# A change to a kernel

A Trainium2 kernel in Tile for eight cores. Each change is traced through the code before it is run; then its result is given, and at the end why.

## The inputs

From the reference program:

~~~python
D_MODEL = 1024
BATCH = 1
SEQ = 512
DEPTH = 2
CONV_WIDTH = 3
A_WIDTH = D_MODEL // 2
A_HEADS = 8
B_WIDTH = D_MODEL // 2
POOL_WINDOWS = (2, 4, 8, 16)
N_POOL_GROUPS = len(POOL_WINDOWS)
POOL_GROUP = B_WIDTH // N_POOL_GROUPS
EVEN_IN = 3 * A_WIDTH + B_WIDTH
HEAD_DIM = 64
N_HEADS = D_MODEL // HEAD_DIM
DILATED_PAIRS = ((128, 1), (512, 4), (2048, 16))
N_REL_BUCKETS = 32
REL_MAX_DISTANCE = 2048
D_FF = 2816
EPS = 1e-6
MASK_VALUE = -1e30
N_EVEN = (DEPTH + 1) // 2
N_ODD = DEPTH // 2
kernel_name = "hybrid_conv_pool_dilated_attn_trunk"
_drawn_inputs = setup_float32
def setup_float32(seed: int = 0) -> dict:
    key = jax.random.key(0)
    ks = jax.random.split(key, 20)
    f32 = jnp.float32
    def nrm(k, shape, scale):
        return jax.random.normal(k, shape, f32) * scale
    return {
        "x": nrm(ks[0], (BATCH, SEQ, D_MODEL), 1.0),
        "rel_bias": nrm(ks[1], (N_REL_BUCKETS, N_HEADS), 0.5),
        "even_norm": 1.0 + nrm(ks[2], (N_EVEN, D_MODEL), 0.02),
        "even_w_in": nrm(ks[3], (N_EVEN, D_MODEL, EVEN_IN), D_MODEL ** -0.5),
        "even_conv_w": nrm(ks[4], (N_EVEN, CONV_WIDTH, A_WIDTH), CONV_WIDTH ** -0.5),
        "even_pool_w": nrm(ks[5], (N_EVEN, N_POOL_GROUPS, POOL_GROUP, POOL_GROUP), POOL_GROUP ** -0.5),
        "even_pool_scale": 1.0 + nrm(ks[6], (N_EVEN, B_WIDTH), 0.02),
        "even_w_out": nrm(ks[7], (N_EVEN, D_MODEL, D_MODEL), D_MODEL ** -0.5),
        "odd_norm": 1.0 + nrm(ks[8], (N_ODD, D_MODEL), 0.02),
        "odd_w_qkv": nrm(ks[9], (N_ODD, D_MODEL, 3 * D_MODEL), D_MODEL ** -0.5),
        "odd_q_norm": 1.0 + nrm(ks[10], (N_ODD, HEAD_DIM), 0.02),
        "odd_k_norm": 1.0 + nrm(ks[11], (N_ODD, HEAD_DIM), 0.02),
        "odd_w_o": nrm(ks[12], (N_ODD, D_MODEL, D_MODEL), D_MODEL ** -0.5),
        "ffn_norm": 1.0 + nrm(ks[13], (DEPTH, D_MODEL), 0.02),
        "ffn_w_up": nrm(ks[14], (DEPTH, D_MODEL, 2 * D_FF), D_MODEL ** -0.5),
        "ffn_conv_w": nrm(ks[15], (DEPTH, CONV_WIDTH, 2 * D_FF), CONV_WIDTH ** -0.5),
        "ffn_conv_b": nrm(ks[16], (DEPTH, 2 * D_FF), 0.02),
        "ffn_w_down": nrm(ks[17], (DEPTH, D_FF, D_MODEL), D_FF ** -0.5),
    }
def setup_float32(seed=0):
    import zlib
    import numpy as np
    out = dict(_drawn_inputs(seed))
    spreads = {}
    factors = {'even_pool_scale': 5.192,
     'odd_norm': 8.0,
     'odd_q_norm': 8.0,
     'odd_k_norm': 8.0,
     'ffn_norm': 3.309,
     'ffn_conv_b': 3.44}
    for name, (base, spread) in spreads.items():
        noise = np.random.default_rng([zlib.crc32(name.encode()), seed]).standard_normal(out[name].shape)
        drawn = base * np.exp(spread * noise) if base else spread * noise
        out[name] = __import__('jax').numpy.asarray(drawn.astype(out[name].dtype))
    for name, factor in factors.items():
        out[name] = (out[name] * factor).astype(out[name].dtype)
    return out
def setup_inputs():
    return {k: jnp.asarray(v).astype(jnp.bfloat16) for k, v in setup_float32(0).items()}
~~~

## The kernel

This version passes the check below. Parts that the changes do not touch are left out, as marked.

~~~python
import math
from contextlib import ExitStack
import numpy as np
from concourse import mybir
import concourse.bass as bass
from concourse.masks import make_identity
G8 = [list(range(8))]
BF = mybir.dt.bfloat16
F16 = mybir.dt.float16
F32 = mybir.dt.float32
ACTF = mybir.ActivationFunctionType
ALU = mybir.AluOpType
S = 512
NC = 4
T = 128
EPS = 1e-6
ALL = ("core_a", "core_b", "hbm")
def input_shard_spec():
# ... lines 19 to 24 stand in the diff
        "ffn_w_down": (None, ALL, None),
        "even_conv_w": (None, None, ALL),
    }
def _bucket(d):
    d = np.asarray(d)
    f = np.maximum(d, 1).astype(np.float32)
    large = 16 + (np.log(f / np.float32(16)) / np.float32(math.log(2048 / 16)) * np.float32(16)).astype(np.int32)
    large = np.minimum(large, 31)
    return np.where(d < 16, d, large)
def _rel_consts():
    e = np.arange(640)
    d = 511 - e
    mult = ((d >= 0) & (d <= 128)).astype(np.float64) + ((d >= 0) & (d % 4 == 0)) + ((d >= 0) & (d % 16 == 0))
    ok = (d >= 0) & (mult > 0)
    add = np.where(ok, np.log(np.maximum(mult, 1.0)), -1e30).astype(np.float32)
# ... lines 40 to 51 left out
        band = ((j - i >= 0) & (j - i < k)).astype(np.float32)
        t[c, :, 0:128] = band / np.minimum(j + 1, k) - (i == j)
        t[c, :, 128:256] = band / k - (i == j)
        t[c, :, 256:384] = (j + 128 - i < k) / np.float32(k)
    return t
class Bank:
    def __init__(self):
        self.uses = 0
        self.phys = None
class Op:
    __slots__ = ("gate", "chunk", "stage", "table", "alts", "dur", "eng", "preds", "succs", "banks", "dma", "lat", "prio", "path", "done", "left", "idx")
# ... lines 63 to 77 stand in the diff
        o.alts, o.dur, o.eng, o.dma, o.lat = [(eng, dur, fn), *alt], dur, eng, dma, lat
        o.idx, o.succs, o.banks, o.done = len(self.ops), [], [], None
        preds = set()
        for k in r:
            if k in self.lastw:
                preds.add(self.lastw[k])
        for k in w:
            if k in self.lastw:
                preds.add(self.lastw[k])
            preds.update(self.reads.get(k, ()))
        for k in r:
            self.reads.setdefault(k, []).append(o.idx)
        for k in w:
            self.lastw[k] = o.idx
            self.reads[k] = []
        for b in {k for k in (*r, *w) if isinstance(k, Bank)}:
            b.uses += 1
            o.banks.append(b)
        preds.discard(o.idx)
        o.preds = preds
        for p in preds:
            self.ops[p].succs.append(o.idx)
        self.ops.append(o)
    def run(self):
# ... lines 102 to 111 left out
        free = {e: 0.0 for e in self.LAT}
        dma_free = 0.0
        table = None
        banks = [[0.0, i] for i in range(len(self.physical))]
        while ready:
            best = None
            for o in ready:
                need = sum(b.phys is None for b in o.banks)
                if need > len(banks):
                    continue
                t0 = sorted(banks)[need - 1][0] if need else 0.0
                pick = None
                for a in o.alts:
                    e = a[0]
                    t = max(t0, free[e])
                    for p in o.preds:
                        q = ops[p]
                        t = max(t, q.done - (self.LAT[e] - self.SELF[e] if q.eng == e and not q.dma else 0.0))
# ... lines 130 to 136 stand in the diff
                key = (round(pick[0] / 0.06), -o.prio - (self.BOOST if o.banks and not need else 0.0), o.idx)
                if best is None or key < best[0]:
                    best = (key, pick[0], o, pick[1])
            _, t, o, (eng, dur, fn) = best
            ready.remove(o)
            for b in o.banks:
                if b.phys is None:
# ... lines 144 to 150 stand in the diff
            free[eng] = t + dur
            end = t + dur
            if o.dma:
                dma_free = max(dma_free, end + (0.4 if eng == "P" else 0.55)) + o.dma
                end = dma_free
            o.done = end + o.lat + self.LAT[eng]
            for b in o.banks:
                b.uses -= 1
                if b.uses == 0:
                    banks.append([o.done, b.phys])
            fn()
# ... lines 162 to 165 left out
        assert all(o.done is not None for o in ops)
# ... lines 167 to 175 left out
        plan = Planner(banks[:7])
        _record(nc, tc, ins, outs, cp, dp, stack, plan, banks[7])
def _record(nc, tc, ins, outs, cp, dp, stack, plan, spare):
    V, A, P, PE, SP = nc.vector, nc.scalar, nc.gpsimd, nc.tensor, nc.sync
    eng_obj = {"V": V, "A": A, "P": P, "SP": SP}
    out = outs[0]
    ins = {k: v.ap() if hasattr(v, "ap") and callable(getattr(v, "ap")) else v[tuple(slice(None) for _ in v.shape)] for k, v in ins.items()}
    x = ins["x"][0]
    pid = SP.partition_id()
# ... lines 185 to 189 left out
    def ps(b):
        return plan.physical[b.phys]
    def load(dst, src, w, kb, r=(), eng="SP"):
        plan(eng, 0.5, lambda: eng_obj[eng].dma_start(out=dst(), in_=src()), r=r, w=[w], dma=kb / 345.0, lat=0.8)
    def mm(n, fn, r, w, cnt=1):
        plan("PE", cnt * 0.067 * max(n, 64) / 128, fn, r=r, w=w)
    def evac(n, dst, src, r, w, scaled=None):
        kw = {} if scaled is None else {"scale": scaled}
        fa = lambda: A.activation(dst, src(), ACTF.Copy, **kw)
        if scaled is None:
            fv = lambda: V.tensor_copy(out=dst, in_=src())
        else:
            fv = lambda: V.tensor_scalar(out=dst, in0=src(), scalar1=scaled, scalar2=None, op0=ALU.mult)
        plan("A", 0.055 + n / 1200 + (0.11 if scaled is not None else 0.0), fa, r, w,
             alt=[("V", 0.07 + n / 960 + (0.06 if scaled is not None else 0.0), fv)])
    def tt(n, out_, in0, in1, op, r, w):
        plan("V", 0.07 + n / 1920, lambda: V.tensor_tensor(out=out_(), in0=in0(), in1=in1(), op=op), r, w,
# ... lines 207 to 226 stand in the diff
    wo = T_([128, 1024], BF, "wo")
    oh = T_([32, 640], F16, "oh")
    addt = T_([2, 640], F32, "addt")
    rb = T_([32, 2], BF, "rb")
    idb = T_([128, 128], BF, "idb")
    idh = T_([128, 128], F16, "idh")
    ones = T_([128, 128], F16, "ones")
    onesb = T_([128, 1], BF, "onesb")
# ... lines 235 to 241 stand in the diff
    fw = [T_([128, 24], F32, f"fw{l}") for l in range(2)]
    fexp = [T_([128, 2, 6, 128], F16, f"fexp{l}") for l in range(2)]
    xres = T_([128, S], F32, "xres")
    jf = T_([128, 128], F32, "jf")
    ttab = [T_([128, 512], F32, f"ttab{h}") for h in range(2)]
    ra = [[T_([128, 8, T], F16, f"ra{s}_{c}") for c in range(NC)] for s in range(4)]
    xgs = [[T_([128, 8, T], F16, f"xg{s}_{c}") for c in range(NC)] for s in range(3)]
    stss = [[T_([128, 8, 1], F32, f"sts{s}_{c}") for c in range(NC)] for s in range(3)]
    ogs = [T_([128, 8, T], BF, f"og{c}") for c in range(NC)]
    tdr = dp.tile([2, 640], F32, name="tdr")
    def col(i):
        return pc[:, i:i + 1]
    _tmp = {}
    def tmp(shape, dt, name, i, n=2):
        k = (name, i % n)
# ... lines 257 to 263 stand in the diff
        sem = sems.pop()
        def go():
            inc = cc.remote_dma_broadcast_einops(dst, src, remote_sem=sem, rearrange="R p S f -> S p R f")
            cc.wait_inc(sem, inc, acquire=[dst])
        plan("P", 0.1, go, r=r, w=[w], dma=0.73, lat=0.22)
    def all_gather(dst, src, r, w, d=0.73):
        sem = sems.pop()
        def go():
# ... lines 272 to 297 stand in the diff
    row(rows[10:11, :], ins["odd_norm"], 4, "P")
    for i, nm in ((11, "odd_q_norm"), (12, "odd_k_norm")):
        g = ins[nm]
# ... lines 301 to 314 stand in the diff
             ("crow", l), 8, r=["crow"])
    load(lambda: crow[12:16, 0:352],
         lambda: ins["ffn_conv_b"].rearrange("l (h c f) -> l h c f", h=2, c=8)[:, :, bass.ds(pid, 1), :].rearrange("l h c f -> l h (c f)"),
         ("crow", 2), 8, r=["crow"])
    for l in range(2):
        plan("P", 0.4, lambda l=l: P.memset(wu[l][:, :, :, 352:384], 0.0), w=[("wupad", l)])
    def load_ffn(l):
        sv = ins["ffn_w_up"][l].rearrange("(k p) (h c f) -> p k h c f", p=128, h=2, c=8)
        for h in range(2):
            for kk in range(4):
                dst = wu[l][:, kk * 2:kk * 2 + 2, h, 0:352]
                sl = sv[:, kk * 2:kk * 2 + 2, h]
                yield dst, (lambda sl=sl: sl[:, :, bass.ds(pid, 1), :].rearrange("p k c f -> p k (c f)")), ("wu", l, h, kk), 180
# ... lines 328 to 339 stand in the diff
            for kk in range(2):
                gated(wqkv[:, kk * 4:kk * 4 + 4, j, :], lambda j=j, kk=kk: qv[:, kk * 4:kk * 4 + 4, j, bass.ds(pid, 1), :].rearrange("p k c f -> p k (c f)"),
                      ("wqkv", j, kk), 256, after=("vb", 0, 0, 0))
        gated(wo[:], lambda: ins["odd_w_o"][0], "wo", 256, after=("vb", 0, 0, 0))
    b = Bank()
# ... lines 345 to 357 stand in the diff
    for hf in range(2):
        b = Bank()
        mm(512, lambda b=b, hf=hf: PE.matmul(ps(b)[64:128, :], pwt[:], wog[:, hf * 512:hf * 512 + 512], start=True, stop=True), ["pwt", "wog"], [b])
        evac(512, wm[64:128, hf * 512:hf * 512 + 512], lambda b=b: ps(b)[64:128, :], [b], [("wmb", hf)])
    b = Bank()
    for t in range(3):
        mm(16, lambda b=b, t=t: PE.matmul(ps(b)[:, t * 16:t * 16 + 16], crow[:, t * 128:t * 128 + 128], idb[:16, :16], start=True, stop=True),
           ["crow", "idb", ("crow", 0), ("crow", 1), ("crow", 2)], [b])
    for l in range(2):
        for h in range(2):
            def fwc(b=b, l=l, h=h):
                wv = fw[l][:, h * 12:h * 12 + 12].rearrange("p (t w) -> p t w", w=4)
                cvv = ps(b)[:, 0:48].rearrange("p (t r) -> p t r", r=16)
                V.tensor_scalar(out=wv[:, :, 0:3], in0=cvv[:, :, l * 6 + h:l * 6 + h + 5:2], scalar1=1.0, scalar2=None, op0=ALU.mult)
                V.tensor_scalar(out=wv[:, :, 3:4], in0=cvv[:, :, 12 + l * 2 + h:13 + l * 2 + h], scalar1=1.0, scalar2=None, op0=ALU.mult)
            plan("V", 0.15, fwc, [b], [("fw", l, h)])
        for tap in range(2):
            for h in range(2):
                io = lambda l=l, tap=tap, h=h: (fexp[l][:, tap, h * 3:h * 3 + 3], fw[l][:].rearrange("p (t w) -> p t w", w=4)[:, h * 3:h * 3 + 3, tap].unsqueeze(2).to_broadcast([128, 3, 128]))
                plan("P", 0.42, lambda io=io: P.tensor_copy(out=io()[0], in_=io()[1]), [("fw", l, h)], [("fexp", l, tap, h)],
                     alt=[("A", 0.41, lambda io=io: A.activation(io()[0], io()[1], ACTF.Copy))])
    b = Bank()
# ... lines 380 to 386 stand in the diff
        load(lambda: addt[:], lambda: add_d[:], "addt", 5)
        load(lambda: rb[:], lambda: ins["rel_bias"].rearrange("b (c h) -> b c h", h=2)[:, bass.ds(pid, 1), :].rearrange("b c h -> b (c h)"), "rb", 4)
        load(lambda: jf[:], lambda: flip_d[:], "jf", 64)
        for lo, hi in ((0, 512), (512, 640)):
            b = Bank()
            mm((hi - lo), lambda b=b, lo=lo, hi=hi: PE.matmul(ps(b)[0:2, 0:hi - lo], rb[:], oh[:, lo:hi], start=True, stop=True), ["rb", "oh"], [b])
            plan("V", 0.6, lambda b=b, lo=lo, hi=hi: V.tensor_tensor(out=addt[:, lo:hi], in0=ps(b)[0:2, 0:hi - lo], in1=addt[:, lo:hi], op=ALU.add), [b], ["addt"])
        load(lambda: tdr[:], lambda: addt[:], "tdr", 5, r=["addt"])
        for h in range(2):
            tr_, kt = tmp([128, 512], F32, "sn", h)
# ... lines 397 to 404 stand in the diff
            evac(512, part[:, hf * 4:hf * 4 + 4, :], lambda hf=hf: ps(halves[hf])[:].rearrange("p (m t) -> p m t", m=4), [halves[hf]], [(kp, hf)])
        r_ = ra[s][c]
# ... lines 407 to 419 stand in the diff
            def total():
                for k in range(8):
                    PE.matmul(ps(bs)[:, 0:T], idh[:], r_[:, k, :], start=(k == 0), stop=(k == 7))
            mm(128, total, [("ra", s, c), "idh"], [bs], cnt=8)
            plan("V", 0.2, lambda: V.tensor_tensor(out=xr, in0=xr, in1=ps(bs)[:, 0:T], op=ALU.add), [bs], [kx])
        pay, kpay = tmp([128, T], F16, f"pay", c)
        plan("V", 0.2, lambda: V.tensor_scalar(out=pay[:], in0=xr, scalar1=col(gcol), scalar2=None, op0=ALU.mult), [kx, "pc"], [kpay],
             alt=[("A", 0.3, lambda: A.activation(pay[:], xr, ACTF.Copy, scale=col(gcol)))])
        xg = xgs[s][c]
        kg = ("xg", s, c)
        all_gather(xg[:], pay[:], kpay, kg)
        sq, ks = tmp([128, T], BF, "sq", c)
        plan("A", 0.2, lambda: A.activation(sq[:], xr, ACTF.Square), [kx], [ks])
        b = Bank()
        mm(1, lambda: PE.matmul(ps(b)[:, 0:1], sq[:], onesb[:], start=True, stop=True), [ks, "onesb"], [b])
        st, kst = tmp([128, 1], F32, "st", c)
        plan("V", 0.07, lambda: V.tensor_scalar(out=st[:], in0=ps(b)[:, 0:1], scalar1=EPS / 8, scalar2=None, op0=ALU.add), [b], [kst])
# ... lines 437 to 441 left out
        plan("P", 0.5, lambda: P.tensor_tensor(out=rstd[:], in0=ms[:], in1=nhalf[:, 0:1], op=ALU.pow), [kms, "nhalf"], [kr])
        if not need_bc:
            ex, kex = tmp([128, 1], F32, "ex", c, 4)
            plan("V", 0.07, lambda: V.tensor_scalar(out=ex[:], in0=ms[:], scalar1=EPS, scalar2=None, op0=ALU.mult), [kms], [kex])
        if not need_bc:
            return (xg, kg), (ex, kex), (rstd, kr)
        dg, kd = tmp([128, 128], F16, "dg", c)
        plan("V", 0.16, lambda: V.tensor_scalar(out=dg[:], in0=idh[:], scalar1=rstd[:], scalar2=None, op0=ALU.mult), [kr, "idh"], [kd])
        b2 = Bank()
        mm(128, lambda: PE.matmul(ps(b2)[:, 0:T], ones[:], dg[:], start=True, stop=True), [kd, "ones"], [b2])
        rbc, kb = tmp([128, T], F16, f"rbc{s}", c, 4)
        evac(128, rbc[:], lambda: ps(b2)[:, 0:T], [b2], [kb])
        return (xg, kg), (rbc, kb)
    def last(c, xr, kx, r_, kp):
        b = Bank()
        mm(512, lambda: PE.matmul(ps(b)[:, 0:T], xr, idf[:], start=True, stop=False), [kx, "idf", (kp, 0), (kp, 1)], [b])
        def total():
# ... lines 459 to 464 stand in the diff
        all_gather(og[:], ft[:], kt, ("og", c))
        load(lambda: out[0, c * T:(c + 1) * T, :], lambda: og[:].rearrange("p r f -> p (r f)"), ("out", c), 256, r=[("og", c)])
    def project(ws, rk):
        halves = []
        for hf in range(2):
            d = Bank()
            def go(d=d, hf=hf):
                for m in range(4):
                    f0 = (hf * 4 + m) * 128
                    for i, (w, r) in enumerate(ws):
                        PE.matmul(ps(d)[:, m * T:(m + 1) * T], w[:, f0:f0 + 128], r, start=(i == 0), stop=(i == len(ws) - 1))
            mm(128, go, rk, [d], cnt=4 * len(ws))
            halves.append(d)
        return halves
    zb = T_([64, 2 + S], F16, "zb")
    plan("V", 0.06, lambda: V.memset(zb[:, 0:2], 0.0), w=[("zb", -1)])
    Y = T_([128, S], F16, "Y")
    pt = T_([128, NC, 64], F16, "pt")
# ... lines 483 to 526 stand in the diff
            if c:
                PE.matmul(ps(po)[64:128, 0:T], pt[:, c - 1, :], wt[:, 256:384], start=True, stop=False)
            PE.matmul(ps(po)[64:128, 0:T], pt[:, c, :], wt[:, 128:256] if c else wt[:, 0:128], start=(c == 0), stop=True)
        mm(128, pool, [("pt", c), ("pt", c - 1), "wt"], [po], cnt=2)
        evac(128, Y[64:128, t0:t0 + T], lambda: ps(po)[64:128, 0:T], [po], [("Yb", c)])
        hs, kh = tmp([64, T], F16, "hs", c)
        evac(128, hs[:], lambda: ps(pj)[0:64, 0:T], [pj], [kh])
        plan("V", 0.2, lambda: V.tensor_tensor(out=zb[:, 2 + t0:2 + t0 + T], in0=ps(pj)[64:128, 0:T], in1=hs[:], op=ALU.mult), [pj, kh], [("zb", c)])
        y, ky = tmp([64, T], F16, "y", c)
        plan("V", 0.16, lambda: V.tensor_scalar(out=y[:], in0=zb[:, 2 + t0:2 + t0 + T], scalar1=pc[0:64, 15:16], scalar2=None, op0=ALU.mult), [("zb", c), "pc"], [ky])
        plan("V", 0.26, lambda: V.scalar_tensor_tensor(out=y[:], in0=zb[:, 1 + t0:1 + t0 + T], scalar=pc[0:64, 14:15], in1=y[:], op0=ALU.mult, op1=ALU.add), [("zb", c), ("zb", c - 1), "pc"], [ky])
        plan("V", 0.26, lambda: V.scalar_tensor_tensor(out=y[:], in0=zb[:, t0:t0 + T], scalar=pc[0:64, 13:14], in1=y[:], op0=ALU.mult, op1=ALU.add), [("zb", c), ("zb", c - 1), "pc"], [ky])
        plan("V", 0.2, lambda: V.tensor_tensor(out=Y[0:64, t0:t0 + T], in0=ps(pj)[0:64, T:2 * T], in1=y[:], op=ALU.mult), [pj, ky], [("Ya", c)])
        halves = project([(wm[:], Y[:, t0:t0 + T])], [("Ya", c), ("Yb", c), "wma", ("wmb", 0), ("wmb", 1)])
        nxt.append(finish(0, c, halves, 8, True))
    def ffn_chunk(l, s, c, cur, gcol, need_bc):
        t0 = c * T
        (xg, kg), (rbc, kb) = cur
        vb = lambda: big[f"vb{l}"]
        if c == 0:
# ... lines 547 to 553 stand in the diff
        for h in range(2):
            b = Bank()
            hs = slice(h * 3, h * 3 + 3)
            for m in range(3):
                def go(b=b, h=h, m=m):
# ... lines 559 to 566 stand in the diff
            for m in range(h * 3, h * 3 + 3):
                plan("A", 0.387, lambda m=m: A.activation(acc[:, m, :], vb()[:, m, 2 + t0:2 + t0 + T], ACTF.Identity, scale=fw[l][:, m * 4 + 2:m * 4 + 3], bias=fw[l][:, m * 4 + 3:m * 4 + 4]),
                     [("vb", l, h, c), ("fw", l, h)], [(ka, m)],
                     alt=[("V", 0.17, lambda m=m: V.tensor_scalar(out=acc[:, m, :], in0=vb()[:, m, 2 + t0:2 + t0 + T], scalar1=fw[l][:, m * 4 + 2:m * 4 + 3], scalar2=fw[l][:, m * 4 + 3:m * 4 + 4], op0=ALU.mult, op1=ALU.add))])
            am = [(ka, m) for m in range(h * 3, h * 3 + 3)]
            tt(384, lambda hs=hs: t1[:, hs, :], lambda hs=hs: vb()[:, hs, 1 + t0:1 + t0 + T], lambda hs=hs: fexp[l][:, 1, hs], ALU.mult, [*rv, ("fexp", l, 1, h)], [(k1, h)])
            tt(384, lambda hs=hs: t1[:, hs, :], lambda hs=hs: t1[:, hs, :], lambda hs=hs: t2[:, hs, :], ALU.add, [(k2, h)], [(k1, h)])
            tt(384, lambda hs=hs: acc[:, hs, :], lambda hs=hs: acc[:, hs, :], lambda hs=hs: t1[:, hs, :], ALU.add, [(k1, h)], am)
        th, kt = tmp([128, 3, T], F16, "th", c)
        g_, u_ = [(ka, m) for m in range(3)], [(ka, m) for m in range(3, 6)]
        plan("A", 0.45, lambda: A.activation(th[:], acc[:, 0:3, :], ACTF.Silu), g_, [kt], table="silu")
        hb, kh = tmp([128, 3, T], F16, "hb", c)
        tt(384, lambda: hb[:], lambda: th[:], lambda: acc[:, 3:6, :], ALU.mult, [kt, *u_], [kh])
        halves = project([(wd[l][0:kp, kt_, :], hb[0:kp, kt_, :]) for kt_, kp in ((0, 128), (1, 128), (2, 96))], [kh, *(("wd", l, t) for t in range(3))])
        return finish(s, c, halves, gcol, need_bc)
    kT = T_([128, S], F16, "kT")
    vt = T_([128, NC, 128], F16, "vt")
    def attention(c, cur):
        t0 = c * T
# ... lines 586 to 588 left out
        for k4 in range(2):
            def go(k4=k4):
                for k in range(k4 * 4, k4 * 4 + 4):
                    PE.matmul(ps(qp)[:, 0:384], xg[:, k, :], wqkv[:, k].rearrange("p j f -> p (j f)"), start=(k == 0), stop=(k == 7))
            mm(384, go, [kg, *(("wqkv", j, k4) for j in range(3))], [qp], cnt=4)
        sq, ksq = tmp([128, 256], F32, "sqq", c)
        plan("A", 0.3, lambda: A.activation(sq[:], ps(qp)[:, 0:256], ACTF.Square), [qp], [ksq])
        s4, k4_ = tmp([128, 4], F32, "sum4", c)
        plan("V", 0.33, lambda: V.reduce_sum(out=s4[:], in_=sq[:].rearrange("p (a b) -> p a b", a=4), axis=mybir.AxisListType.X), [ksq], [k4_])
        plan("V", 0.13, lambda: V.tensor_scalar(out=s4[:], in0=s4[:], scalar1=1.0 / 64, scalar2=ex[:], op0=ALU.mult, op1=ALU.add), [kex], [k4_])
        r4, kr4 = tmp([128, 4], F32, "r4", c)
        plan("P", 1.0, lambda: P.tensor_tensor(out=r4[:], in0=s4[:], in1=nhalf[:], op=ALU.pow), [k4_, "nhalf"], [kr4])
        qk, kqk = tmp([128, 4, 64], F16, "qk", c)
        plan("V", 0.35, lambda: V.tensor_tensor(out=qk[:], in0=ps(qp)[:, 0:256].rearrange("p (a b) -> p a b", a=4), in1=r4[:].unsqueeze(2).to_broadcast([128, 4, 64]), op=ALU.mult), [qp, kr4], [kqk])
        evac(128, vt[:, c, :], lambda: ps(qp)[:, 256:384], [qp, kr], [("vt", c)], scaled=rstd[:])
        tp_ = Bank()
        for j in range(2):
            mm(128, lambda j=j: PE.matmul(ps(tp_)[:, j * T:(j + 1) * T], qk[:, 2 * j:2 * j + 2, :].rearrange("p a b -> p (a b)"), idh[:], start=True, stop=True), [kqk, "idh"], [tp_])
        qT, kqT = tmp([128, T], F16, "qT", c)
        evac(128, qT[:], lambda: ps(tp_)[:, 0:T], [tp_], [kqT])
        evac(128, kT[:, t0:t0 + T], lambda: ps(tp_)[:, T:2 * T], [tp_, "gqk"], [("kT", c)], scaled=gqk[:])
        op_ = Bank()
        for h in range(2):
            hp = slice(h * 64, h * 64 + 64)
            sp_ = Bank()
            mm(n, lambda hp=hp, sp_=sp_: PE.matmul(ps(sp_)[:, 0:n], qT[hp, :], kT[hp, 0:n], start=True, stop=True), [kqT, *(("kT", j) for j in range(c + 1))], [sp_])
# ... lines 615 to 621 stand in the diff
            rd, krd = tmp([128, 1], F32, "rd", h)
            plan("V", 0.08, lambda rd=rd, den=den: V.reciprocal(out=rd[:], in_=den[:]), [kden], [krd])
            dg, kdg = tmp([128, 128], F16, "dga", h)
            plan("V", 0.16, lambda dg=dg, rd=rd: V.tensor_scalar(out=dg[:], in0=idh[:], scalar1=rd[:], scalar2=None, op0=ALU.mult), [krd, "idh"], [kdg])
            tb = Bank()
            def tps(tb=tb, p_=p_, dg=dg):
                for j in range(c + 1):
                    PE.matmul(ps(tb)[:, j * T:(j + 1) * T], p_[:, j * T:(j + 1) * T], dg[:], start=True, stop=True)
            mm(128, tps, [kp_, kdg], [tb], cnt=c + 1)
            pT, kpT = tmp([128, 512], F16, "pT", h)
            evac(n, pT[:, 0:n], lambda tb=tb: ps(tb)[:, 0:n], [tb], [kpT])
            def pv(hp=hp, pT=pT):
                for j in range(c + 1):
                    PE.matmul(ps(op_)[hp, 0:T], vt[:, j, hp], pT[:, j * T:(j + 1) * T], start=(j == 0), stop=(j == c))
            mm(128, pv, [kpT, *(("vt", j) for j in range(c + 1))], [op_], cnt=c + 1)
        oT, koT = tmp([128, T], F16, "oT", c)
# ... lines 638 to 647 stand in the diff
        plan.chunk, plan.stage = c, 1
        cur.append(ffn_chunk(0, 1, c, nxt[c], 10, False))
    plan.chunk = None
    load_attention()
    nxt = cur
    cur = []
    for c in range(NC):
        plan.chunk, plan.stage = c, 2
        cur.append(attention(c, nxt[c]))
    plan.chunk = None
    for item in load_ffn(1):
        gated(*item, after=("vt", 0))
    for c in range(NC):
# ... lines 661 to 664 stand in the diff
~~~

## The check

Each version is built for the chip and then run in the instruction-level simulator with its race detector on. The run must end, and the outputs must be finite and agree with the reference within bounds. A version can fail by a data race, a semaphore race, a deadlock, NaN or inf, wrong values, a read of memory that it has not written, or a refusal by the build. The simulator fills memory that was never written with NaN and refuses most reads of bytes that still belong to an earlier tile. Tile gives a tile its slot at its first write; tiles of one tag take their slots in the order in which the code first writes them, while other ready work may be reordered; a deadlock over slots is found when the kernel is built.

## Change 1, to the kernel above

~~~diff
--- before.py
+++ after.py
@@ -19,6 +19,7 @@
     return {
         "even_pool_w": (None, ("core_a", "core_b"), "hbm", None),
         "even_pool_scale": (None, ("core_a", "core_b")),
+        "even_norm": (None, ALL),
         "odd_norm": (None, ALL),
         "odd_w_o": (None, ALL, None),
         "ffn_norm": (None, ALL),
@@ -63,15 +64,14 @@
 class Planner:
     LAT = {"PE": 0.2, "V": 0.13, "A": 0.15, "P": 0.08, "SP": 0.1}
     SKEW = (0.0, 0.0, 0.0, 2.0)
-    GATE = 0.3
     LOAD = 1.3
-    BIAS = {}
+    BIAS = {'P': 0.2, 'V': 0.15}
     BOOST = 0.0
     SELF = {"PE": 0.0, "V": 0.13, "A": 0.13, "P": 0.05, "SP": 0.0}
     def __init__(self, banks):
         self.chunk, self.stage = None, 0
         self.ops, self.lastw, self.reads, self.physical, self.filler = [], {}, {}, banks, None
-    def __call__(self, eng, dur, fn, r=(), w=(), dma=0.0, lat=0.0, alt=(), gate=False, table=None):
+    def __call__(self, eng, dur, fn, r=(), w=(), dma=0.0, lat=0.0, alt=(), gate=None, table=None):
         o = Op()
         o.table = table
         o.gate, o.chunk, o.stage = gate, self.chunk, self.stage
@@ -130,7 +130,7 @@
                     if e == "A" and o.table not in (None, table):
                         t = max(t, free[e] + self.LOAD)
                     if o.gate:
-                        t = max(t, dma_free - self.GATE)
+                        t = max(t, dma_free - o.gate)
                     f = t + a[1] + self.BIAS.get(e, 0.0)
                     if pick is None or f < pick[2]:
                         pick = (t, a, f)
@@ -144,7 +144,9 @@
                     banks.sort()
                     b.phys = banks.pop(0)[1]
             if eng == "PE":
-                for _ in range(int((t - max(free[eng], 0.6)) * 0.6 / (0.43 if t < 7.0 else 0.27))):
+                idle = t - max(free[eng], 2.6)
+                dur += 0.06 if idle > 0.05 else 0.0
+                for _ in range(int(idle * 0.9 / 0.213) if t < 6.5 else int(idle * 0.8 / 0.133)):
                     self.filler()
             o.eng = eng
             table = o.table if eng == "A" and o.table else table
@@ -207,20 +209,21 @@
              alt=[("P", 0.1 + n / 490, lambda: P.tensor_tensor(out=out_(), in0=in0(), in1=in1(), op=op))])
     def T_(shape, dt, name):
         return cp.tile(shape, dt, name=name)
-    xt = [T_([128, 1024], BF, f"xt{c}") for c in range(NC)]
+    xns = [T_([128, 8, T], F16, f"xn{c}") for c in range(NC)]
+    sts0 = [T_([128, 8, 1], F32, f"sts0_{c}") for c in range(NC)]
     big = {}
-    big["wi_raw"] = cp.tile([128, 8, 4, 64], BF, name="wi_raw", tag="vb")
+    big["wi_raw"] = T_([128, 8, 4, 64], BF, "wi_raw")
     rows = T_([32, 128], BF, "rows")
-    rown = T_([8, 128], BF, "rown")
+    rown = T_([1, 128], BF, "rown")
     crow = T_([16, 384], BF, "crow")
     xo = T_([128, NC, 128], BF, "xo")
     pw = T_([64, 128], BF, "pw")
     wog = T_([128, 1024], BF, "wog")
     woa = T_([64, 1024], BF, "woa")
     wt = T_([128, 384], F16, "wt")
-    warm = T_([128, 512], BF, "warm")
+    warm = T_([128, 256], BF, "warm")
     idf = T_([128, 128], F32, "idf")
-    pcb = T_([128, 8], BF, "pcb")
+    gown = T_([128, 1], F32, "gown")
     wu = [T_([128, 8, 2, 384], BF, f"wu{l}") for l in range(2)]
     wd = [T_([128, 3, 1024], BF, f"wd{l}") for l in range(2)]
     wqkv = T_([128, 8, 3, 128], BF, "wqkv")
@@ -235,7 +238,6 @@
     nhalf = T_([128, 4], F32, "nhalf")
     dmy = T_([128, 1], F32, "dmy")
     pc = T_([128, 32], F32, "pc")
-    wi = T_([128, 8, 256], F16, "wi")
     gqk = T_([128, 1], F32, "gqk")
     wm = T_([128, 1024], F16, "wm")
     pwt = T_([128, 64], F16, "pwt")
@@ -257,7 +259,7 @@
         if k not in _tmp:
             _tmp[k] = T_(shape, dt, f"{name}_{i % n}")
         return _tmp[k], k
-    every = [t[:] for grp in (*ra, *xgs, *stss, ogs) for t in grp]
+    every = [t[:] for grp in (*ra, *xgs, *stss, ogs, xns, sts0) for t in grp]
     cc = stack.enter_context(tc.collective(replica_groups=G8, shared_outs=every, sems=len(every)))
     sems = list(cc.sems)
     def all_to_all(dst, src, r, w):
@@ -272,26 +274,25 @@
             inc = cc.remote_dma_broadcast_einops(dst, src, remote_sem=sem, repeat="R p f -> S p R f")
             cc.wait_inc(sem, inc, acquire=[dst])
         plan("P", 0.1, go, r=[r], w=[w], dma=d, lat=0.22)
-    plan("V", 0.3, lambda: V.memset(warm[:], 1.0), w=["warm"])
     plan("V", 0.1, lambda: V.memset(rows[:], 0.0), w=["rows"])
     plan("V", 0.06, lambda: V.memset(nhalf[:], -0.5), w=["nhalf"])
     plan("A", 1.4, lambda: A.activation(dmy[:], nhalf[:, 0:1], ACTF.Silu), r=["nhalf"], w=["dmy"], table="silu")
-    plan.filler = lambda: PE.matmul(spare[:], warm[:, 0:128], warm[:], start=True, stop=True)
-    plan("PE", 0.43, plan.filler, r=["warm"], w=["spare"])
+    plan.filler = lambda: PE.matmul(spare[:, 0:256], warm[:, 0:128], warm[:], start=True, stop=True)
     plan("V", 0.21, lambda: V.memset(crow[:], 0.0), w=["crow"])
     plan("P", 1.0, lambda: make_identity(nc, idb[:]), w=["idb"])
     plan("V", 0.1, lambda: V.tensor_copy(out=idh[:], in_=idb[:]), r=["idb"], w=["idh"])
     plan("V", 0.1, lambda: V.memset(ones[:], 1.0), w=["ones"])
     plan("V", 0.06, lambda: V.memset(onesb[:], 1.0 / 1024), w=["onesb"])
     plan("V", 0.2, lambda: V.tensor_copy(out=idf[:], in_=idb[:]), r=["idb"], w=["idf"])
-    load(lambda: xt[0][:], lambda: x[0:128, :], ("xt", 0), 256)
+    for c in range(NC):
+        load(lambda c=c: xo[:, c, :], lambda c=c: x[c * T:(c + 1) * T, :].rearrange("p (r f) -> p r f", f=128)[:, bass.ds(pid, 1), :].rearrange("p r f -> p (r f)"), ("xo", c), 64)
     wi_v = ins["even_w_in"][0].rearrange("(k p) (j c f) -> p k j c f", p=128, j=4, c=8)
     for dst, j in ((0, 0), (1, 2), (2, 1), (3, 3)):
         load(lambda dst=dst: big["wi_raw"][:, :, dst, :],
              lambda j=j: wi_v[:, :, j, bass.ds(pid, 1), :].rearrange("p k c f -> p k (c f)"), ("wi_raw", dst), 256)
     def row(dst, src, i, eng):
         load(lambda: dst, lambda: src, ("row", i), 4, r=["rows"], eng=eng)
-    row(rown[:], ins["even_norm"][0].rearrange("(k f) -> k f", f=128), 0, "A")
+    row(rown[:], ins["even_norm"], 0, "A")
     row(rows[13:16, 0:64], ins["even_conv_w"][0], 1, "A")
     row(rows[16:17, :], ins["even_pool_scale"], 2, "A")
     row(rows[8:10, :], ins["ffn_norm"], 3, "P")
@@ -301,14 +302,11 @@
         row(rows[i:i + 1, :].rearrange("o (h f) -> o h f", h=2), bass.AP(g.tensor, g.offset, [[1, 1], [0, 2], [1, 64]]), i - 6, "P")
     nrow = 7
     rowkeys = [("row", i) for i in range(1, nrow)]
-    for c in range(1, NC):
-        load(lambda c=c: xt[c][:], lambda c=c: x[c * T:(c + 1) * T, :], ("xt", c), 256)
     load(lambda: pw[:], lambda: ins["even_pool_w"][0, 0], "pw", 16)
     w_out = ins["even_w_out"][0]
     load(lambda: wog[:], lambda: w_out[bass.ds((pid // 2) * 128 + 512, 128), :], "wog", 256)
     load(lambda: woa[:], lambda: w_out[bass.ds(pid * 64, 64), :], "woa", 128)
     load(lambda: wt[:], lambda: pool_d[bass.ds(pid, 1)].rearrange("a p f -> (a p) f"), "wt", 96)
-    load(lambda: xo[:], lambda: x.rearrange("(c p) (r f) -> p c r f", p=128, f=128)[:, :, bass.ds(pid, 1), :].rearrange("p c r f -> p c (r f)"), "xo", 256)
     for l in range(2):
         load(lambda l=l: crow[l * 6:l * 6 + 6, 0:352],
              lambda l=l: ins["ffn_conv_w"][l].rearrange("w (h c f) -> w h c f", h=2, c=8)[:, :, bass.ds(pid, 1), :].rearrange("w h c f -> w h (c f)"),
@@ -328,12 +326,16 @@
         for t in range(2):
             yield wd[l][:, t, :], (lambda t=t: ins["ffn_w_down"][l, t * 128:t * 128 + 128]), ("wd", l, t), 256
         yield wd[l][0:96, 2, :], (lambda: ins["ffn_w_down"][l, 256:352]), ("wd", l, 2), 192
-    def gated(dst, sf, key, kb, after=None):
+    def gated(dst, sf, key, kb, after=None, gate=0.8):
         edge = dst[:, 0, 0:1] if len(dst.shape) == 3 else dst[:, 0:1]
-        plan("P", 0.08, lambda: P.memset(edge, 0.0), r=[after] if after else [], w=[key], gate=True)
+        plan("P", 0.08, lambda: P.memset(edge, 0.0), r=[after] if after else [], w=[key], gate=gate)
         load(lambda: dst, sf, key, kb)
-    for item in load_ffn(0):
-        gated(*item)
+    def load_up():
+        for item in list(load_ffn(0))[:8]:
+            gated(*item, gate=1.6)
+    def load_down():
+        for item in list(load_ffn(0))[8:]:
+            gated(*item, after=("Ya", 1), gate=0.6)
     qv = ins["odd_w_qkv"][0].rearrange("(k p) (j c f) -> p k j c f", p=128, j=3, c=8)
     def load_attention():
         for j in range(3):
@@ -345,13 +347,10 @@
     mm(32, lambda b=b: PE.matmul(ps(b)[:, 0:32], rows[:], idb[:32, :32], start=True, stop=True), ["rows", "idb", *rowkeys], [b])
     plan("V", 0.12, lambda b=b: V.tensor_copy(out=pc[:], in_=ps(b)[:, 0:32]), [b], ["pc"])
     b = Bank()
-    mm(8, lambda b=b: PE.matmul(ps(b)[:, 0:8], rown[:], idb[:8, :8], start=True, stop=True), ["idb", ("row", 0)], [b])
-    plan("V", 0.1, lambda b=b: V.tensor_copy(out=pcb[:], in_=ps(b)[:, 0:8]), [b], ["pcb"])
-    for j in range(4):
-        plan("V", 0.6, lambda j=j: V.tensor_tensor(out=wi[:, :, j * 64:j * 64 + 64], in0=big["wi_raw"][:, :, j, :], in1=pcb[:].unsqueeze(2).to_broadcast([128, 8, 64]), op=ALU.mult),
-             ["pcb", ("wi_raw", j)], [("wi", j)], alt=[("P", 1.1, lambda j=j: P.tensor_tensor(out=wi[:, :, j * 64:j * 64 + 64], in0=big["wi_raw"][:, :, j, :], in1=pcb[:].unsqueeze(2).to_broadcast([128, 8, 64]), op=ALU.mult))])
+    mm(1, lambda b=b: PE.matmul(ps(b)[:, 0:1], rown[:], idb[:1, :1], start=True, stop=True), ["idb", ("row", 0)], [b])
+    plan("V", 0.1, lambda b=b: V.tensor_copy(out=gown[:], in_=ps(b)[:, 0:1]), [b], ["gown"])
     plan("V", 0.07, lambda: V.scalar_tensor_tensor(out=gqk[:], in0=col(11), scalar=0.125, in1=col(12), op0=ALU.mult, op1=ALU.mult), ["pc"], ["gqk"])
-    plan("P", 1.0, lambda: P.tensor_copy(out=wm[0:64, :], in_=woa[:]), ["woa"], ["wma"])
+    plan("V", 0.4, lambda: V.tensor_copy(out=wm[0:64, :], in_=woa[:]), ["woa"], ["wma"], alt=[("P", 1.0, lambda: P.tensor_copy(out=wm[0:64, :], in_=woa[:]))])
     b = Bank()
     mm(64, lambda b=b: PE.matmul(ps(b)[:, 0:64], pw[:], idb[:64, :64], start=True, stop=True), ["pw", "idb"], [b])
     plan("V", 0.16, lambda b=b: V.tensor_scalar(out=pwt[:], in0=ps(b)[:, 0:64], scalar1=col(16), scalar2=None, op0=ALU.mult), [b, "pc"], ["pwt"])
@@ -380,7 +379,7 @@
     def go(b=b):
         for c in range(NC):
             PE.matmul(ps(b)[:, c * T:(c + 1) * T], xo[:, c, :], idb[:], start=True, stop=True)
-    mm(128, go, ["xo", "idb"], [b], cnt=4)
+    mm(128, go, [*(("xo", c) for c in range(NC)), "idb"], [b], cnt=4)
     evac(512, xres[:], lambda b=b: ps(b)[:], [b], [("xres", c) for c in range(NC)])
     def rel_tables():
         load(lambda: oh[:], lambda: oh_d[:], "oh", 80)
@@ -397,8 +396,10 @@
             base = tdr[h:h + 1, 0:512]
             load(lambda tr_=tr_: tr_[:], lambda base=base: bass.AP(base.tensor, base.offset, [[1, 128], [1, 512]]), kt, 256, r=["tdr"])
             b = Bank()
-            mm(2048, lambda b=b, tr_=tr_: PE.matmul(ps(b)[:], jf[:], tr_[:], start=True, stop=True), [kt, "jf"], [b])
-            evac(512, ttab[h][:], lambda b=b: ps(b)[:], [b], [("ttab", h)])
+            for lo, hi in ((384, 512), (0, 384)):
+                b = Bank()
+                mm(4 * (hi - lo), lambda b=b, tr_=tr_, lo=lo, hi=hi: PE.matmul(ps(b)[:, 0:hi - lo], jf[:], tr_[:, lo:hi], start=True, stop=True), [kt, "jf"], [b])
+                evac(hi - lo, ttab[h][:, lo:hi], lambda b=b, lo=lo, hi=hi: ps(b)[:, 0:hi - lo], [b], [("ttab", h, lo)])
     def finish(s, c, halves, gcol, need_bc):
         part, kp = tmp([128, 8, T], F16, "part", c)
         for hf in range(2):
@@ -407,13 +408,19 @@
         all_to_all(r_[:], part[:], [(kp, 0), (kp, 1)], ("ra", s, c))
         xr = xres[:, c * T:(c + 1) * T]
         kx = ("xres", c)
-        if gcol is None:
+        if gcol is None and c == NC - 1:
             return last(c, xr, kx, r_, kp)
-        if s == 1 or s == 2:
+        if s != 0:
             q4, kq = tmp([128, 4, T], F16, "q4", c)
             tt(512, lambda: q4[:], lambda: r_[:, 0:4, :], lambda: r_[:, 4:8, :], ALU.add, [("ra", s, c)], [kq])
             plan("V", 0.2, lambda: V.tensor_tensor(out=q4[:, 0:2, :], in0=q4[:, 0:2, :], in1=q4[:, 2:4, :], op=ALU.add), [kq], [kq])
             plan("V", 0.13, lambda: V.tensor_tensor(out=q4[:, 0, :], in0=q4[:, 0, :], in1=q4[:, 1, :], op=ALU.add), [kq], [kq])
+            if gcol is None:
+                fb, kf = tmp([128, T], BF, "fb", c)
+                plan("V", 0.2, lambda: V.tensor_tensor(out=fb[:], in0=xr, in1=q4[:, 0, :], op=ALU.add), [kq, kx], [kf])
+                b = Bank()
+                mm(128, lambda: PE.matmul(ps(b)[:, 0:T], fb[:], idb[:], start=True, stop=True), [kf, "idb"], [b])
+                return store(c, b)
             plan("V", 0.2, lambda: V.tensor_tensor(out=xr, in0=xr, in1=q4[:, 0, :], op=ALU.add), [kq], [kx])
         else:
             bs = Bank()
@@ -459,6 +466,8 @@
             for k in range(8):
                 PE.matmul(ps(b)[:, 0:T], r_[:, k, :], idh[:], start=False, stop=(k == 7))
         mm(128, total, [("ra", 3, c), "idh"], [b], cnt=8)
+        store(c, b)
+    def store(c, b):
         ft, kt = tmp([128, T], BF, "ft", c, 4)
         evac(128, ft[:], lambda: ps(b)[:, 0:T], [b], [kt])
         og = ogs[c]
@@ -483,44 +492,40 @@
     nxt = []
     def mixer(c):
         t0 = c * T
-        junk, kj = tmp([128, 1024], BF, "junk", 0, 1)
-        ss, kss = tmp([128, 2], F32, "ss", c, 4)
-        for hf in range(2):
-            sl = slice(hf * 512, hf * 512 + 512)
-            fa = lambda hf=hf, sl=sl: A.activation(junk[:, sl], xt[c][:, sl], ACTF.Square, scale=1.0 / 32, accum_out=ss[:, hf:hf + 1])
-            plan("A", 0.62, fa, [("xt", c)], [(kj, hf), (kss, hf)])
+        junk, kj = tmp([128, T], F32, "junk", c)
+        ss, kss = tmp([128, 1], F32, "ss", c, 4)
+        plan("V", 0.21, lambda: V.tensor_tensor_reduce(out=junk[:], in0=xo[:, c, :], in1=xo[:, c, :], scale=1.0 / 1024, scalar=EPS / 8, op0=ALU.mult, op1=ALU.add, accum_out=ss[:]), [("xo", c)], [kj, kss])
+        all_gather(sts0[c][:], ss[:], kss, ("sts0", c), 0.02)
+        me, kme = tmp([128, 1], F32, "mme", c, 4)
+        plan("V", 0.08, lambda: V.reduce_sum(out=me[:], in_=sts0[c][:].rearrange("p r o -> p (r o)"), axis=mybir.AxisListType.X), [("sts0", c)], [kme])
         rstd, kr = tmp([128, 1], F32, "mrstd", c, 4)
-        me, kme = tmp([128, 1], F32, "mme", c, 4)
-        plan("V", 0.07, lambda: V.tensor_scalar(out=me[:], in0=ss[:, 0:1], scalar1=ss[:, 1:2], scalar2=EPS, op0=ALU.add, op1=ALU.add), [(kss, 0), (kss, 1)], [kme])
         plan("P", 0.5, lambda: P.tensor_tensor(out=rstd[:], in0=me[:], in1=nhalf[:, 0:1], op=ALU.pow), [kme, "nhalf"], [kr])
         dg, kd = tmp([128, 128], F16, "mdg", c)
         plan("V", 0.16, lambda: V.tensor_scalar(out=dg[:], in0=idh[:], scalar1=rstd[:], scalar2=None, op0=ALU.mult), [kr, "idh"], [kd])
-        xn, kxn = tmp([128, 8, T], F16, "xn0", c)
-        for hf in range(2):
-            b = Bank()
-            def go(b=b, hf=hf):
-                for k in range(4):
-                    PE.matmul(ps(b)[:, k * T:(k + 1) * T], xt[c][:, (hf * 4 + k) * 128:(hf * 4 + k + 1) * 128], dg[:], start=True, stop=True)
-            mm(128, go, [("xt", c), kd], [b], cnt=4)
-            dst = xn[:, hf * 4:hf * 4 + 4, :]
-            src = lambda b=b: ps(b)[:].rearrange("p (m t) -> p m t", m=4)
-            evac(512, dst, src, [b], [(kxn, hf)])
+        b = Bank()
+        mm(128, lambda b=b: PE.matmul(ps(b)[:, 0:T], xo[:, c, :], dg[:], start=True, stop=True), [("xo", c), kd], [b])
+        pay, kpay = tmp([128, T], F16, "mpay", c)
+        evac(128, pay[:], lambda b=b: ps(b)[:, 0:T], [b, "gown"], [kpay], scaled=gown[:])
+        xn = xns[c]
+        kxn = ("xn", c)
+        all_gather(xn[:], pay[:], kpay, kxn)
+        wi = lambda k, a, b: big["wi_raw"][:, k, a:b, :].rearrange("p j f -> p (j f)")
         pj = Bank()
         for m in range(2):
             for k4 in range(2):
                 def go(m=m, k4=k4):
                     for k in range(k4 * 4, k4 * 4 + 4):
                         if m == 0:
-                            PE.matmul(ps(pj)[:, 0:T], wi[:, k, 0:128], xn[:, k, :], start=(k == 0), stop=(k == 7))
+                            PE.matmul(ps(pj)[:, 0:T], wi(k, 0, 2), xn[:, k, :], start=(k == 0), stop=(k == 7))
                         else:
-                            PE.matmul(ps(pj)[0:64, T:2 * T], wi[:, k, 128:192], xn[:, k, :], start=(k == 0), stop=(k == 7))
-                mm(128, go, [(kxn, k4), *((("wi", 0), ("wi", 1)) if m == 0 else (("wi", 2),))], [pj], cnt=4)
+                            PE.matmul(ps(pj)[0:64, T:2 * T], wi(k, 2, 3), xn[:, k, :], start=(k == 0), stop=(k == 7))
+                mm(128, go, [kxn, *((("wi_raw", 0), ("wi_raw", 1)) if m == 0 else (("wi_raw", 2),))], [pj], cnt=4)
         pq = Bank()
         for k4 in range(2):
             def go(k4=k4):
                 for k in range(k4 * 4, k4 * 4 + 4):
-                    PE.matmul(ps(pq)[:, 0:64], xn[:, k, :], wi[:, k, 192:256], start=(k == 0), stop=(k == 7))
-            mm(64, go, [(kxn, k4), ("wi", 3)], [pq], cnt=4)
+                    PE.matmul(ps(pq)[:, 0:64], xn[:, k, :], wi(k, 3, 4), start=(k == 0), stop=(k == 7))
+            mm(64, go, [kxn, ("wi_raw", 3)], [pq], cnt=4)
         evac(64, pt[:, c, :], lambda: ps(pq)[:, 0:64], [pq], [("pt", c)])
         po = Bank()
         def pool():
@@ -547,7 +552,7 @@
             def alloc():
                 big[f"vb{l}"] = cp.tile([128, 6, 2 + S], F16, name=f"vb{l}", tag="vb")
                 V.memset(big[f"vb{l}"][:, :, 0:2], 0.0)
-            plan("V", 0.07, alloc, [], [*(("wi_raw", j) for j in range(4)), *(("vb", 0, h, cc_) for h in range(2) for cc_ in range(NC) if l), *(("vb", l, h, cc_) for h in range(2) for cc_ in range(-1, NC))])
+            plan("V", 0.07, alloc, [], [*(("vb", 0, h, cc_) for h in range(2) for cc_ in range(NC) if l), *(("vb", l, h, cc_) for h in range(2) for cc_ in range(-1, NC))])
         acc, ka = tmp([128, 6, T], F16, "acc", c)
         t1, k1 = tmp([128, 6, T], F16, "t1", c)
         t2, k2 = tmp([128, 6, T], F16, "t2", c)
@@ -559,8 +564,13 @@
                     for k in range(8):
                         PE.matmul(ps(b)[:, m * T:(m + 1) * T], wu[l][:, k, h, m * 128:(m + 1) * 128], xg[:, k, :], start=(k == 0), stop=(k == 7))
                 mm(128, go, [kg, *(("wu", l, h, kk) for kk in range(4)), ("wupad", l)], [b], cnt=8)
-            plan("V", 0.47, lambda b=b, hs=hs: V.tensor_tensor(out=vb()[:, hs, 2 + t0:2 + t0 + T], in0=ps(b)[:, 0:384].rearrange("p (m t) -> p m t", m=3),
-                 in1=rbc[:].unsqueeze(1).to_broadcast([128, 3, T]), op=ALU.mult), [b, kb], [("vb", l, h, c)])
+            if h == 0:
+                raw, kraw = tmp([128, 3, T], F16, "raw", c)
+                evac(384, raw[:], lambda b=b: ps(b)[:, 0:384].rearrange("p (m t) -> p m t", m=3), [b], [kraw])
+                tt(384, lambda: vb()[:, 0:3, 2 + t0:2 + t0 + T], lambda: raw[:], lambda: rbc[:].unsqueeze(1).to_broadcast([128, 3, T]), ALU.mult, [kraw, kb], [("vb", l, h, c)])
+            else:
+                plan("V", 0.47, lambda b=b, hs=hs: V.tensor_tensor(out=vb()[:, hs, 2 + t0:2 + t0 + T], in0=ps(b)[:, 0:384].rearrange("p (m t) -> p m t", m=3),
+                     in1=rbc[:].unsqueeze(1).to_broadcast([128, 3, T]), op=ALU.mult), [b, kb], [("vb", l, h, c)])
             rv = [("vb", l, h, c), ("vb", l, h, c - 1)]
             plan("P", 0.87, lambda hs=hs: P.tensor_tensor(out=t2[:, hs, :], in0=vb()[:, hs, t0:t0 + T], in1=fexp[l][:, 0, hs], op=ALU.mult), [*rv, ("fexp", l, 0, h)], [(k2, h)],
                  alt=[("V", 0.27, lambda hs=hs: V.tensor_tensor(out=t2[:, hs, :], in0=vb()[:, hs, t0:t0 + T], in1=fexp[l][:, 0, hs], op=ALU.mult))])
@@ -615,7 +625,7 @@
             sn, ksn = tmp([128, 512], F32, "sn", h)
             nm, knm = tmp([128, 1], F32, "nm", h)
             plan("V", 0.1 + n / 960, lambda sp_=sp_, sn=sn, nm=nm, h=h: V.tensor_tensor_reduce(out=sn[:, 0:n], in0=ps(sp_)[:, 0:n], in1=ttab[h][:, 384 - t0:512], scale=-1.0, scalar=3e38, op0=ALU.add, op1=ALU.min, accum_out=nm[:]),
-                 [sp_, ("ttab", h)], [ksn, knm])
+                 [sp_, ("ttab", h, 384), *([("ttab", h, 0)] if c else [])], [ksn, knm])
             p_, kp_ = tmp([128, 512], F16, "p", h)
             den, kden = tmp([128, 1], F32, "den", h)
             plan("A", 0.28 + n / 1200, lambda p_=p_, sn=sn, nm=nm, den=den: A.activation(p_[:, 0:n], sn[:, 0:n], ACTF.Exp, scale=-1.0, bias=nm[:], accum_out=den[:]), [ksn, knm], [kp_, kden], table="exp")
@@ -638,10 +648,12 @@
         evac(128, oT[:], lambda: ps(op_)[:, 0:T], [op_], [koT])
         halves = project([(wo[:], oT[:])], [koT, "wo"])
         return finish(2, c, halves, 9, True)
+    load_up()
     for c in range(NC):
         plan.chunk = c
         mixer(c)
     plan.chunk = None
+    load_down()
     rel_tables()
     cur = []
     for c in range(NC):
@@ -661,4 +673,7 @@
         plan.chunk, plan.stage = c, 3
         ffn_chunk(1, 3, c, cur[c], None, False)
     with tc.manual_schedule():
+        V.memset(warm[:], 1.0)
+        for _ in range(9):
+            plan.filler()
         plan.run()
~~~

### Trace

1. The diff, in order.
 - The spec adds `"even_norm": (None, ALL)`.
 - The planner gets `BIAS`, a numeric `gate`, and a new filler count.
 - Tiles: `xt`, `wi`, `pcb` go. `xns`, `sts0`, `gown` come. `wi_raw` leaves tag "vb", `rown` becomes [1,128], `warm` [128,256].
 - `every` grows by 8 buffers, and so does the semaphore list.
 - `warm`'s memset and the first fillers move to the manual schedule. `xo` is loaded by four DMAs.
 - `load_up` and `load_down` split the layer-0 loads. `pcb` and the `wi` scaling become `gown`. The `wm` copy gets V first.
 - `ttab` is made in two column ranges with two keys.
 - `finish` takes the q4 path for s=3, c<3. `store` is split from `last`.
 - `mixer` uses a distributed norm with two gathers.
 - `vb`'s alloc drops the `wi_raw` keys. In the FFN, h=0 passes through `raw`.

2. Sharding of `even_norm`. The input is (1,1024), so each core gets (1,128), the shape of `rown`. `row(rown[:], ins["even_norm"], 0, "A")` writes key ("row",0), all 128 elements. The matmul has lhsT `rown` [1,128] and rhs `idb[:1,:1]`, giving out [128,1] with one feature per partition. V copies it to `gown` under "gown". Is its slice the one that pairs with `xo`? `xo` takes r=pid of 128 features, and `odd_norm`, sharded by ALL, is applied to the residual of those same features. The orders agree.

3. The norm statistic. `tensor_tensor_reduce(... scale=1.0/1024, scalar=EPS/8, op0=mult, op1=add, accum_out=ss)`. Is the scalar the initial value of the accumulation? The attention call, `scale=-1.0, scalar=3e38, op1=min`, makes sense only that way: sn = -(s+t), nm = min. So ss = sum(x²)/1024 + EPS/8 over 128 features. Eight gathered values summed give mean + EPS, as the old `me` did. `junk` and `ss` are fp32, so no low-precision accumulation arises. Both inputs are one access pattern, with one start quadrant.

4. The gathers. `all_gather(sts0[c][:], ss[:], kss, ("sts0", c), 0.02)`: [128,1] into [128,8,1], written by the collective and read by `reduce_sum` through ("sts0", c). `xns[c]` receives `pay` [128,128] into [128,8,128] and is read by the projections through `kxn = ("xn", c)`. Each buffer is received into once, so no remote write meets an old reader. Semaphores: `ra` 16, `xgs` 12, `stss` 12, `ogs` 4, `xns` 4, `sts0` 4 make 52, one pop for each receive buffer, and `sems=len(every)` is 52. The Trainium skill gives 256 per core. No two waits share one.

5. Can the cores wait in a circle? Every core runs one program in one planned order. Each gather's source (ss, or the mpay evacuation) is a predecessor planned earlier, and `wait_inc` sits on P after the send. Nothing a send needs is queued behind that wait. `mpay` has two slots: chunk 2's evacuation rewrites chunk 0's after the planner's WAR key and Tile's tracked read of the source. Closed, except that the collective's internals are not printed.

6. Orientation and operands. `matmul(ps(b)[:,0:T], xo[:,c,:], dg[:])` gives out[f,t] = x[t,f]·rstd[t], and the evacuation scales partition f by `gown[f]`. Gathered, xn[p,r,t] is feature r*128+p, matching `wi_v`'s "(k p)". `wi(k,0,2)` is 128 contiguous columns holding slots 0 and 1. `wi(k,2,3)` and `wi(k,3,4)` are 64 each, the columns formerly 128:192 and 192:256. BF16 against F16 operands are both two-byte. The m=1 group starts in pj's bank after the m=0 group finished: both write `pj`, so the order m=0/k4=0, 0/1, 1/0, 1/1 is forced and a cleared has_written bit harms no open sum.

7. Slots. Tag "vb" now holds only vb0 and vb1. For l=1 the alloc still writes all ("vb",0,h,cc) keys, so it follows every vb0 reader in the order. `wi_raw` is its own tile, so dropping its keys removes no needed wait. Space: out go xt 8192, wi 4096, xn0 4096, 512 of `warm`, 1024 of `junk` per partition. In come xns 8192, wi_raw 4096, raw 1536, mpay 512, fb 512 and small tiles. The total shrinks.

8. `xo` chunks. Four loads write ("xo",0) to ("xo",3). `xres`'s matmul lists all four, and the mixer reads its own. No reader of the bare "xo" key remains in print.

9. Loads. `list(load_ffn(0))[:8]` is 2 halves × 4 kk, all of `wu[0]`. The remaining three are `wd`, gated after ("Ya",1), which exists because `load_down()` follows the mixers. Both are recorded before `ffn_chunk(0,...)`, so its reads find the keys. `gate=None` skips the gate test, and `GATE` has no printed use left.

10. `ttab`. Ranges 384:512 and 0:384 cover 512 columns, with lambdas binding `b`, `lo`, `hi`. Chunk 0 reads 384:512 and waits on ("ttab",h,384). Chunk 1 reads 256:512 and chunk 3 0:512, both waiting on both keys. The spare `b = Bank()` before the loop enters no op and takes no bank.

11. FFN h=0. `evac(384, raw[:], ...)` writes F16 [128,3,128], then `tt` multiplies by broadcast `rbc` into vb[0:3]. The P alternative reads only SBUF, as GpSimd must. Is `raw` rebound before the lambda runs? Only h=0 assigns it in each call. Could F16 overflow before rstd? xg is already F16 and the weights are of order 1/32 over 1024 terms, so values stay far below 65504.

12. `finish` for s=3. c=0..2 take q4, where ("ra",3,c) feeds the halving adds. `fb` = xr + q4[:,0] in BF16, transposed by `idb` exactly, then `store`. c=3 takes `last`, which ends in `store(c, b)`. `store` is defined before any call runs. In this branch `b` is not rebound after capture. The extra BF16 rounding falls where the output is BF16 anyway.

13. Fillers. `V.memset(warm[:], 1.0)` precedes nine matmuls into `spare[:, 0:256]`, which only PE touches. A negative idle gives an empty range. `warm` is written before it is read, and Tile supplies the wait.

14. Bank supply in the planner: four held pj banks leave three of seven, and pj's consumers (hs, zb, Y), with y between them, need no bank of their own, so they drain. Some ready-list lines are left out.

15. No step found a fault. The riskiest new access is the projection's read of `xns[c]` filled by remote cores, closed by `cc.wait_inc(sem, inc, acquire=[dst])` with the `kxn` key. What remains is the unprinted collective and planner code. The forecast is that the version passes.

Verdict before the run: it passes the check (chance of passing: 84 in 100).

### Result

The version deadlocked.

~~~text
concourse.bass_interp.DeadlockException: Deadlock detected!
Tile sts0_0_116 (needed by I-205, InstRemoteDMABroadcastHostgenTriggerAnt from kernel.py::263) is waiting for a slot of tag 'sts0_0' (without tag= or offset=, a tile's tag is its name) of pool 'const' (bufs=1); all of that tag's slots are held by sts0_0_187.
Tile sts0_1_117 (needed by I-205, InstRemoteDMABroadcastHostgenTriggerAnt from kernel.py::263) is waiting for a slot of tag 'sts0_1' (without tag= or offset=, a tile's tag is its name) of pool 'const' (bufs=1); all of that tag's slots are held by sts0_1_188.
Tile sts0_2_118 (needed by I-205, InstRemoteDMABroadcastHostgenTriggerAnt from kernel.py::263) is waiting for a slot of tag 'sts0_2' (without tag= or offset=, a tile's tag is its name) of pool 'const' (bufs=1); all of that tag's slots are held by sts0_2_189.
Tile sts0_3_119 (needed by I-205, InstRemoteDMABroadcastHostgenTriggerAnt from kernel.py::263) is waiting for a slot of tag 'sts0_3' (without tag= or offset=, a tile's tag is its name) of pool 'const' (bufs=1); all of that tag's slots are held by sts0_3_190.
If the tiles on a line above must be live at the same time, raise bufs= for their tag or give some of them another tag.
Core 0, ins I-356, InstRemoteDMABroadcastHostgenTriggerAnt from kernel.py::274 deadlocked waiting for instruction I-205, InstRemoteDMABroadcastHostgenTriggerAnt from kernel.py::263 to complete in instruction I-356
Core 0, ins I-357, InstRemoteWaitInc from kernel.py::275 deadlocked waiting for instruction I-356, InstRemoteDMABroadcastHostgenTriggerAnt from kernel.py::274 to complete in instruction I-357
Core 0, ins I-357, InstRemoteWaitInc from kernel.py::275 deadlocked waiting for instruction I-205, InstRemoteDMABroadcastHostgenTriggerAnt from kernel.py::263 to start in instruction I-357
Core 0, ins I-359, InstDMACopy from kernel.py::195 deadlocked waiting for instruction I-357, InstRemoteWaitInc from kernel.py::275 to start in instruction I-359
[cut]
~~~

## Trying a fix

The first four lines name tiles `sts0_0_116` to `sts0_3_119`, which wait for slots held by `sts0_0_187` to `sts0_3_190`. The change adds `sts0` with the names `f"sts0_{c}"`. The existing `stss` uses `f"sts{s}_{c}"`, which at s=0 gives the same four strings. `T_` passes no tag, so the name is the tag, and each tag has one slot in pool `const`. Counting the `T_` calls from 116, `stss[0][0]` is number 187. `every` lists `stss` before `sts0`, and `cc = stack.enter_context(...)`, line 263 and instruction I-205, needs both sets at once. The gather I-356 and its wait I-357, lines 274 and 275, are stuck behind it. The two sets need separate tags or, as the message says, a higher `bufs=` for their tag. Renaming the added tiles supplies them without widening the pool. No other printed pair of names collides: `xn{c}` and `xg{s}_{c}` differ, and the old `xn0` temporary is gone.

~~~diff
--- before.py
+++ after.py
@@ -211,5 +211,5 @@
         return cp.tile(shape, dt, name=name)
     xns = [T_([128, 8, T], F16, f"xn{c}") for c in range(NC)]
-    sts0 = [T_([128, 8, 1], F32, f"sts0_{c}") for c in range(NC)]
+    sts0 = [T_([128, 8, 1], F32, f"mixst_{c}") for c in range(NC)]
     big = {}
     big["wi_raw"] = T_([128, 8, 4, 64], BF, "wi_raw")
~~~

With the tags `mixst_0` to `mixst_3`, all 52 receive buffers can be live at I-205, so its wait for slots ends and the waits behind it follow. The cost is four more slots of 32 bytes of data per partition, small beside the space the change frees. The build stopped before the numbers and the races were tested, so the distributed norm, the `raw` path and the split `ttab` could still hide a fault. Their keys and shapes agree on paper. Chance of passing: 86 in 100.

The patched version passed the check.

The run confirms that four distinct tags end the deadlock and that no further fault stops the check; the patched version was not run on a chip. The patch cures the fault, adds no order and gives up nothing of the change. Naming the `stss` tiles differently would serve as well. "without widening the pool" is true of `bufs` only: the pool gains the four slots that the forecast counts.

## Why change 1 failed

By the message, a tile without `tag=` or `offset=` takes its name as its tag, and pool 'const' gives each tag one slot. The one opening of the collective needs both tiles of each pair live, so neither can be released. `every` lists `stss` before `sts0`, which fits `stss` taking the slots first. Before the change only `stss` used these names, which protected it. The failure is one of building: no program comes out.

The trace in hindsight. Step 4 read `sts0` and counted `stss` 12 and `sts0` 4 among the 52 buffers without expanding either name. The counts are right: 52 buffers need 52 semaphores. They also need 52 slots at once, and four names occur twice, leaving 48. Step 7 asked about slots but looked only at tag "vb" and at bytes. Expanding both formats there would have shown the clash before the run.

Step 5 also rests on a false premise: "`wait_inc` sits on P after the send". By default that call only declares a coming count, executes nothing and holds no engine; this core's later reads and writes of the `acquire=` buffer wait. The step sought a cycle between cores, while this one lies over slots inside one core's build. Step 15 named the access to `xns` as the riskiest, and that access was not at fault: the patched version leaves it as it was and passes.

To carry over. When a change adds tiles whose names are formatted strings in a pool where the name is the tag, expand every format for its first indices and compare with the existing ones, especially where one collective needs all the tiles live together.
